# A change to a kernel

A Trainium2 kernel in raw Bass. Each change is traced through the code before it is run; then its result is given, and at the end why.

## The inputs

From the reference program:

~~~python
D_MODEL = 1024
BATCH = 1
SEQ = 512
DEPTH = 2
GRID_W = 64
CTX_LEN = 256
N_EVEN = (DEPTH + 1) // 2
N_ODD = DEPTH // 2
N_MOD = 6
ATT_WIDTH = D_MODEL // 2
HY_WIDTH = D_MODEL - ATT_WIDTH
ATT_V_DIM = 128
ATT_HEADS = ATT_WIDTH // ATT_V_DIM
ATT_QK_DIM = ATT_V_DIM // 2
Q_COLS = ATT_HEADS * 2 * ATT_QK_DIM
K_COLS = ATT_HEADS * 2 * ATT_QK_DIM
V_COLS = ATT_HEADS * ATT_V_DIM
KV_START = Q_COLS
HY_START = Q_COLS + K_COLS + V_COLS
HY_COLS = 3 * HY_WIDTH
IN_COLS = HY_START + HY_COLS
Q_BLOCK = 128
ROPE_BASE = 10000.0
HY_POS_EMB = 33
HY_FILTER_HIDDEN = 64
HY_SHORT_CONV = 3
HY_DECAY_TARGET = 1e-2
HY_FAST_DECAY_PCT = 0.3
HY_SLOW_DECAY_PCT = 1.5
HY_FILTER_STD = 0.005
POOL_WINDOWS = (2, 4, 8, 16)
POOL_GROUPS = len(POOL_WINDOWS)
POOL_GROUP_DIM = D_MODEL // POOL_GROUPS
D_FF = 4 * D_MODEL
NORM_EPS = 1e-6
SUBLN_EPS = 1e-5
LRU_WIDTH = D_MODEL
LRU_BLOCKS = 8
LRU_BLOCK_W = LRU_WIDTH // LRU_BLOCKS
CONV_W = 4
LRU_C = 8.0
MLA_HEADS = 8
QK_NOPE = 128
QK_ROPE = 64
def setup_inputs(seed=0):
    out = dict(first_inputs(seed))
    for name, value in second_inputs(seed + 1).items():
        if name != "x":
            out[name + "_2"] = value
    return out
def setup_inputs(seed=0):
    import zlib
    import numpy as np
    out = dict(_drawn_inputs(seed))
    spreads = {}
    factors = {'norm1_g': 3.292,
     'mix_b_out': 6.543,
     'lam_q1': 7.462,
     'lam_k1': 3.005,
     'lam_q2': 8.0,
     'lam_k2': 6.724,
     'subln_g': 5.003,
     'hy_conv_b': 8.0,
     'hy_pos_b1': 8.0,
     'hy_freq1': 8.0,
     'hy_pos_b2': 7.807,
     'hy_freq2': 8.0,
     'pool_scale': 4.847,
     'conv_b_2': 4.994,
     'lru_ba_2': 47.095,
     'lru_bx_2': 21.934,
     'q_norm_g_2': 8.0,
     'kv_norm_g_2': 8.0,
     'final_norm_g_2': 26.456}
    for name, (base, spread) in spreads.items():
        noise = np.random.default_rng([zlib.crc32(name.encode()), seed]).standard_normal(out[name].shape)
        drawn = base * np.exp(spread * noise) if base else spread * noise
        out[name] = jnp.asarray(drawn.astype(out[name].dtype))
    for name, factor in factors.items():
        out[name] = (out[name] * factor).astype(out[name].dtype)
    return out
~~~

## The kernel

This version passes the check below. Parts that the changes do not touch are left out, as marked.

~~~python
import math
import numpy as np
import concourse.bass as bass
from concourse import mybir
D, T, C = 1024, 512, 256
P = 128
KD = D // P
FF = 4 * D
F2 = -(-8 * D // (3 * 256)) * 256
SLOT = 2048
RING = 3
ADA_COLS = 384
# ... lines 13 to 18 stand in the diff
KEYS1 = T + C
POOL = (2, 4, 8, 16)
# ... lines 21 to 50 left out
class Stage:
    def __init__(self, index, name, slots, kt, mt):
        self.index, self.name, self.slots, self.kt, self.mt = index, name, slots, kt, mt
        self.outs = {"k": 4, "v": 6, "gateup": 1, "down": 0, "out2": 0}.get(name, mt)
        self.staged = name not in ("gate_b", "qkv", "gate_a", "gateup", "down", "out2")
# ... lines 56 to 61 stand in the diff
        st = Stage(i, *s)
        st.slot0, st.evac0, st.staged0, st.taken0 = slot, evac, staged, taken
        slot += st.slots
        evac += st.slots * st.outs
# ... lines 66 to 79 stand in the diff
    def __init__(self, index, st, shift, apart):
        self.index, self.st, self.g0 = index, st, st.slot0
        self.buf, self.col = shift
        self.apart = apart
class Signal:
    def __init__(self, nc, ctx, name, step=1):
        self.sem = ctx.enter_context(nc.semaphore(name))
        self.step, self.raised, self.seen = step, 0, {}
    def next(self, me, n=1):
        self.seen[me.name] = self.seen.get(me.name, 0) + n
        return self.seen[me.name] * self.step
# ... lines 91 to 93 left out
        self.done = Signal(nc, ctx, f"{name}_done")
    def count(self, ins, sig):
        sig.raised += 1
        self.last = (sig, sig.raised)
        return ins
    def own(self):
        sig, n = self.last
        return sig.sem, n * sig.step
def build(nc, a, out):
# ... lines 103 to 105 left out
    stages = make_stages()
    ctx = ExitStack()
    with ctx:
        base0 = (nc.sbuf_base + 31) // 32 * 32
        total = (nc.sbuf_bytes_remaining - 64) // 4
        ctx.enter_context(nc.sbuf_tensor("slab", [P, total], f32))
# ... lines 112 to 120 left out
        xh = place("x_hi", [P, KD, T], f32r)
        xl = place("x_lo", [P, KD, T], f32r)
        raw_at = cursor[0]
        raw = place("w_raw", [P, RING, SLOT])
# ... lines 125 to 127 left out
        small = place("small", [P, 8, T])
        big_at = cursor[0]
        big = place("big", [P, 32, T])
# ... lines 131 to 134 left out
        rstd = place("rstd", [P, T])
        sq = place("squares", [P, 2, T])
        t1 = place("t1", [P, T])
        ones = place("ones", [P, P])
        ident = place("ident", [P, P])
        causal = place("causal", [P, P])
        acc = place("ada_acc", [P, ADA_COLS])
        vec = place("vec", [P, VEC_N])
        mods = place("mods", [P, 2, 48])
# ... lines 144 to 149 left out
        cols = place("cols", [P, 32])
# ... lines 151 to 160 left out
        lamp, eps6, eps5, lame, neglam, postg = (cols[:, 0:2], cols[:, 2:3], cols[:, 3:4], cols[:, 4:6],
# ... lines 162 to 166 left out
        ps = ctx.enter_context(nc.psum_tensor("psum", [P, 8, T], f32))
        def B(i, n=T):
            return ps[:, i, 0:n]
        def V(name, j=0, n=1, p=P):
            return vec[0:p, VEC[name][0] + j:VEC[name][0] + j + n]
        signals = {}
        def S(name, step=1):
            if name not in signals:
                signals[name] = Signal(nc, ctx, name, step)
            return signals[name]
        def L(name):
            return S(name, 16)
        w_loaded = [L("w_loaded%d" % r) for r in range(RING)]
# ... lines 180 to 203 stand in the diff
            (hybrid[0][0], (0, 0), False), (hybrid[0][5], (0, 24), True),
            (hybrid[1][0], (1, 0), False), (hybrid[1][5], (1, 24), True)))]
# ... lines 206 to 226 left out
        LRU_W = small[:, 0:4, :].rearrange("p a t -> p (a t)").rearrange("p (g n) -> p g n", g=16)
        steps1 = [(hd, q) for hd in range(HEADS1) for q in range(T // P)]
        def rows1(n):
# ... lines 230 to 238 stand in the diff
        def _(eng):
            me = engines["sync"]
            me.e = eng
            def load(dst, src, sig):
                me.count(eng.dma_start(dst, src).then_inc(L(sig).sem, 16), L(sig))
            def load_first_ada(n):
                b = n % ADA_DEEP
                if n >= ADA_DEEP:
# ... lines 247 to 256 stand in the diff
                eng.dma_start(ada_w[:, half, :], a["ada%d" % layer][2 * c + half]).then_inc(ada_loaded[half].sem, 16)
            def load_slot(st, s):
                g = st.slot0 + s
                if g >= RING:
                    eng.wait_ge(slot_done.sem, g - RING + 1)
                eng.dma_start(raw[:, g % RING, 0:st.floats], a["w%d" % st.index][s]).then_inc(w_loaded[g % RING].sem, 16)
                if g >= 2:
                    before, b = slots[g - 2]
                    for layer, c, n, half in before.ada.get(b, []):
                        load_ada(layer, c, n, half)
            def load_stage(st, first=0):
                for s in range(first, st.slots):
                    load_slot(st, s)
# ... lines 270 to 277 left out
            for n in range(2, CTX_ADA_N):
                load_first_ada(n)
            load(big[:, 28:30, :], a["rope1"].rearrange("b p t -> p b t"), "rope1_loaded")
# ... lines 281 to 289 stand in the diff
            load(small[0:33, 6, 0:64], a["pos_w1"], "filter_loaded")
            load(extra[0:33, 0, :], a["pos_z"], "filter_loaded")
# ... lines 292 to 305 stand in the diff
            load_slot(mlp1[0], 3)
            load(small[:, 4, :].bitcast(i32), a["pos2"], "pos2_loaded")
            for st in mlp1:
                load_stage(st, 4 if st is mlp1[0] else 0)
            load_slot(mlp2[0], 0)
            load_slot(mlp2[0], 1)
            eng.wait_ge(slot_done.sem, stages[9].slot0)
# ... lines 313 to 341 left out
        def _(eng):
            me = engines["tensor"]
            me.e = eng
            mm = nc.tensor.matmul
# ... lines 346 to 357 left out
            def slot(st, s, x_h, x_l, wait_k=None, x_read=None):
# ... lines 359 to 382 left out
                            ins.then_inc(x_read.sem, 1)
                ins.then_inc(slot_done.sem, 1)
            def next_k(k):
                eng.wait_ge(x_ready.sem, x_ready.next(me))
# ... lines 387 to 393 stand in the diff
                for kk in range(KD):
                    at = kk % 4 * ADA_COLS
                    ins = mm(dst, sc2[:, kk, :], w_of(kk // 4)[:, at:at + ADA_COLS], start=kk == 0, stop=kk == KD - 1)
                ins.then_inc(ada_cols.sem, 1)
            def turn(at, rows):
                for t in range(3):
                    ins = mm(ps[:, 7, at + 2 * t:at + 2 * t + 2], rows[0:2, t * P:(t + 1) * P], ident[0:2, 0:2],
                             start=True, stop=True)
                return ins
# ... lines 403 to 414 stand in the diff
                    mm(B(6), ones[:], t1[:], start=True, stop=False)
                    mm(B(6), eps_ones[:], first_sum, start=False, stop=True)
                    ins = mm(B(5), ones[:], first_sum, start=True, stop=True)
# ... lines 418 to 420 left out
            def shift_columns(site):
                eng.wait_ge(S("shift_summed").sem, site.index + 1)
# ... lines 423 to 425 left out
            def products(st, x_h, x_l, first_waits=True):
                site = site_of.get(st.slot0)
                for s in range(st.slots):
                    if site and s == 0:
# ... lines 430 to 433 left out
                        shift_columns(site)
# ... lines 435 to 443 stand in the diff
                        products(st, xh, xl, first_waits=n == 0)
# ... lines 445 to 454 left out
            eng.wait_ge(L("ident_loaded").sem, L("ident_loaded").next(me))
            me.count(mm(ps[:, 7, 0:2], ones[0:64, :], lamp[0:64, :], start=True, stop=True).then_inc(S("lam_sums").sem, 1), S("lam_sums"))
# ... lines 457 to 459 left out
            for n in range(CTX_ADA_N):
                eng.wait_ge(ada_used.sem, n + 1)
                ins = turn(8 + 6 * n, first_rows[:, n, :])
            me.count(ins.then_inc(S("ada_turned").sem, 1), S("ada_turned"))
# ... lines 464 to 469 left out
            def scores1(n):
                hd, q = steps1[n]
                for c in range(2):
                    eng.wait_ge(S("exp1").sem, max(0, 2 * (n - 1) + c + 1))
                    r = slice(64 * c, 64 * c + 64)
                    mm(ps[:, 2 * c, :], big[r, hd, q * P:(q + 1) * P], KT1[r, hd, 0:T], start=True, stop=True)
# ... lines 476 to 504 stand in the diff
            eng.wait_ge(S("sines").sem, S("sines").next(me))
            me.count(mm(ps[0:64, 1, :], small[0:64, 6, 64:128], extra[0:64, 1, :], start=True, stop=True).then_inc(S("pos_out").sem, 1), S("pos_out"))
# ... lines 507 to 518 left out
            eng.wait_ge(L("dft_loaded").sem, L("dft_loaded").next(me, 2))
# ... lines 520 to 524 left out
            for n in range(16):
                which, part, f = n // 8, n // 4 % 2, n % 4
                eng.wait_ge(S("spectrum_out").sem, max(0, n - 3))
                for t in range(4):
# ... lines 529 to 539 stand in the diff
                for j in range(4):
                    mm(B(4 + j), big[:, 8 + f, j * P:(j + 1) * P], big[:, f, :], start=f == 0, stop=False)
                    ins = mm(B(4 + j), big[:, 12 + f, j * P:(j + 1) * P], small[:, 4 + f, :], start=False, stop=f == 3)
# ... lines 543 to 547 left out
            eng.wait_ge(L("pool_loaded").sem, L("pool_loaded").next(me, 2))
            for n in range(KD):
# ... lines 550 to 552 left out
                for k in range(2):
                    at = (2 * g + k) * 256 + m * P
# ... lines 555 to 558 left out
            for l in range(2):
# ... lines 560 to 590 left out
                def scores2(i):
                    n, pair, hd, q = n0 + i, i // 8, i % 8 // 4, i % 4
# ... lines 593 to 637 left out
        def _(eng):
# ... lines 639 to 643 left out
                eng.wait_ge(S("root_used").sem, max(0, S("root_ready").raised))
# ... lines 645 to 651 left out
                me.count(act(rstd[:, 0:n], B(6, n), ACT.Sqrt, bias=eps, scale=1.0 / width).then_inc(S("root_ready").sem, 1), S("root_ready"))
# ... lines 653 to 660 left out
            def tile_part(m, site=None):
                before = sum_added.seen.get("scalar", 0)
                if site is merged:
# ... lines 664 to 666 left out
                    act(sq[:, 1, :] if m else t1[:], h[:, m, :], ACT.Square,
                        scale=V("final_g", m)).then_inc(part_squared.sem, 1)
# ... lines 669 to 676 left out
            def root(site=None):
                eng.wait_ge(S("root_used").sem, S("root_ready").raised)
                eng.wait_ge(S("ssq_ready").sem, S("ssq_ready").next(me))
                me.count(act(rstd[:], B(6), ACT.Sqrt, bias=eps12[:] if site is merged else eps6,
                             scale=1.0 / D).then_inc(S("root_ready").sem, 1), S("root_ready"))
# ... lines 682 to 698 left out
            def split_hi(g):
                st = slots[g][0]
                r = g % RING
                eng.wait_ge(w_loaded[r].sem, 16 * (g // RING + 1))
                act(wh[:, r, 0:st.floats], raw[:, r, 0:st.floats], ACT.Copy).then_inc(w_hi_ready.sem, 1)
# ... lines 704 to 724 left out
            def angle_sine(st, s):
                if st is mlp1[1] and s in (2, 4):
                    eng.wait_ge(S("angles2").sem, S("angles2").next(me))
                    at = small[:, 5 if s == 2 else 6, :]
# ... lines 729 to 784 left out
            stage(mixed[1], lambda s, o, r, dst: act(
                dst[:, 0:T if o < 2 else C], B(2 * r + o) if o < 2 else B(4 + 2 * r + o - 2, C), ident_f,
                bias=V("mix_b_in", 4 + 2 * s + o % 2)))
# ... lines 788 to 790 left out
            def exps1(n):
                for c in range(2):
# ... lines 793 to 799 left out
                    me.count(act(dst, ps[:, 2 * c:2 * c + 2, :].rearrange("p a t -> p (a t)")[:, 0:KEYS1],
# ... lines 801 to 806 stand in the diff
                    exps1(n + 1)
                eng.wait_ge(S("turns1").sem, n + 1)
                if q == 0:
                    eng.wait_ge(S("values1").sem, max(0, hd))
                me.count(act(small[:, 0:6, q * P:(q + 1) * P],
# ... lines 812 to 826 stand in the diff
                eng.wait_ge(*me.own())
# ... lines 828 to 834 left out
            me.count(act(sq[0:1, 0, :], ps[0:1, 6, :], ACT.Copy, scale=V("dft_scale", p=1)).then_inc(S("nyquist_read").sem, 1), S("nyquist_read"))
            eng.wait_ge(*me.own())
            for n in range(16):
# ... lines 838 to 842 left out
                elif f == 0:
                    ins = act(dst, B(n % 4), ACT.Copy, scale=V("dft_scale"))
                else:
# ... lines 846 to 853 stand in the diff
                evacuate(mixed[4], s, lambda s, o, r, dst: act(dst, B(2 * r + o), ident_f, bias=bias_out[:, 2 * s + o:2 * s + o + 1]))
                for m in (2 * s, 2 * s + 1):
                    eng.wait_ge(staging_used.sem, mixed[4].staged0 + m + 1)
# ... lines 857 to 865 left out
            for l in range(2):
                scaled_his(sites[2 + 2 * l])
                stage(hybrid[l][0], lru_in)
                def lru_gates(t):
# ... lines 870 to 872 left out
                    me.count(act(big[:, 28, :], B(4), ACT.Sigmoid, bias=V("ba%d" % l, t)).then_inc(me.done.sem, 1), me.done)
# ... lines 874 to 917 left out
                eng.wait_ge(S("root_used").sem, S("root_ready").raised)
# ... lines 919 to 944 left out
        def _(eng):
# ... lines 946 to 948 left out
            def inverse_root(n=T):
                eng.wait_ge(S("root_ready").sem, S("root_ready").next(me))
                me.count(v.reciprocal(rstd[:, 0:n], rstd[:, 0:n]).then_inc(me.done.sem, 1), me.done)
                eng.wait_ge(*me.own())
# ... lines 953 to 1010 left out
                me.count(v.tensor_copy(cols[:, 31:32], cols[:, 30:31]).then_inc(S("root_used").sem, 1), S("root_used"))
# ... lines 1012 to 1043 left out
            def split_lo(g):
                st = slots[g][0]
                r, n = g % RING, st.floats
                eng.wait_ge(w_hi_ready.sem, g + 1)
                v.tensor_tensor(wl[:, r, 0:n], raw[:, r, 0:n], wh[:, r, 0:n].bitcast(f32), ALU.subtract).then_inc(w_split.sem, 1)
# ... lines 1049 to 1066 left out
            def ada_products(layer, n, half):
                c = sc2[:, :, 0] if layer < 2 else V("c_2", 0, 8)
# ... lines 1069 to 1079 stand in the diff
                    else:
                        me.count(ins.then_inc(ada_read.sem, 1), ada_read)
                        eng.wait_ge(*me.own())
# ... lines 1083 to 1106 stand in the diff
                    me.count(v.tensor_copy(sq[:, 0, :], small[:, 4, :].bitcast(i32)).then_inc(me.done.sem, 1), me.done)
                    eng.wait_ge(*me.own())
                    me.count(v.tensor_scalar(small[:, 7, :], sq[:, 0, :], 0.0, None, ALU.is_equal).then_inc(me.done.sem, 1), me.done)
                    eng.wait_ge(*me.own())
                    me.count(v.tensor_scalar(sq[:, 0, :], sq[:, 0, :], V("inv_freq"), None, ALU.mult).then_inc(me.done.sem, 1), me.done)
                    eng.wait_ge(*me.own())
                    me.count(reduce_angle(small[:, 5, :], sq[:, 0, :], 0.25, t1[:]).then_inc(S("angles2").sem, 1), S("angles2"))
                    eng.wait_ge(*me.own())
                if st is mlp1[1] and s == 3:
                    me.count(reduce_angle(small[:, 6, :], sq[:, 0, :], 0, t1[:]).then_inc(S("angles2").sem, 1), S("angles2"))
                    eng.wait_ge(*me.own())
                if st is mlp1[1] and s == 5:
                    eng.wait_ge(S("sines2").sem, S("sines2").next(me, 2))
                    me.count(v.tensor_scalar(small[:, 6, :], small[:, 6, :], V("rope_sign"), None, ALU.mult).then_inc(me.done.sem, 1), me.done)
# ... lines 1121 to 1218 left out
            eng.wait_ge(S("ada_turned").sem, S("ada_turned").next(me))
            turned = ps[:, 7, 8:8 + 6 * CTX_ADA_N].rearrange("p (m b) -> p m b", b=2)
            me.count(v.tensor_tensor(mods[:, 0, 0:3 * CTX_ADA_N], turned[:, :, 0], V("ada_b0", 0, 3 * CTX_ADA_N), ALU.add).then_inc(me.done.sem, 1), me.done)
            eng.wait_ge(*me.own())
            me.count(v.tensor_tensor(modc[:], turned[:, :, 1], V("ada_b0", 0, 3 * CTX_ADA_N), ALU.add).then_inc(me.done.sem, 1), me.done)
# ... lines 1224 to 1253 left out
            me.count(v.tensor_tensor(neglam, lame[:, 1:2], lame[:, 0:1], ALU.subtract).then_inc(me.done.sem, 1), me.done)
# ... lines 1255 to 1257 left out
            me.count(v.tensor_scalar(postg, V("subln_g"), 1.0 - LAM_INIT, None, ALU.mult).then_inc(me.done.sem, 1), me.done)
# ... lines 1259 to 1271 left out
            eng.wait_ge(L("rope1_loaded").sem, L("rope1_loaded").next(me))
            eng.wait_ge(L("vbias_loaded").sem, L("vbias_loaded").next(me))
# ... lines 1274 to 1279 stand in the diff
                    if o < 2:
# ... lines 1281 to 1291 stand in the diff
                    dst = big[:, 16 + j, :] if j < 8 else t1[:]
                    def conv(x, q):
# ... lines 1294 to 1298 left out
                                                    ALU.mult, ALU.add), q, wait=True)
                        if j >= 8:
# ... lines 1301 to 1306 stand in the diff
                for c in range(2):
                    at = 2 * (n % 2) + c
                    eng.wait_ge(S("scores1").sem, S("scores1").next(me))
                    me.count(v.reduce_max(rowmax[:, at:at + 1], ps[:, 2 * c:2 * c + 2, :].rearrange("p a t -> p (a t)")[:, 0:KEYS1], AX).then_inc(me.done.sem, 1), me.done)
                    eng.wait_ge(*me.own())
                    me.count(v.tensor_scalar(negmax[:, at:at + 1], rowmax[:, at:at + 1], -(64 ** -0.5), None, ALU.mult).then_inc(S("negmax1").sem, 1), S("negmax1"))
                    eng.wait_ge(*me.own())
            def combine1(n):
                at = 2 * (n % 2)
                eng.wait_ge(S("exp1").sem, S("exp1").next(me, 2))
                me.count(v.reciprocal(rsum[:, at:at + 2], sums[:, at:at + 2]).then_inc(me.done.sem, 1), me.done)
                eng.wait_ge(*me.own())
                me.count(v.tensor_tensor(rsum[:, at + 1:at + 2], rsum[:, at + 1:at + 2], neglam, ALU.mult).then_inc(me.done.sem, 1), me.done)
                eng.wait_ge(*me.own())
                me.count(v.tensor_scalar(rows1(n), rows1(n), rsum[:, at:at + 1], None, ALU.mult).then_inc(me.done.sem, 1), me.done)
                eng.wait_ge(*me.own())
# ... lines 1323 to 1345 stand in the diff
                                        ALU.mult, ALU.add).then_inc(me.done.sem, 1), me.done)
# ... lines 1347 to 1349 left out
            eng.wait_ge(L("filter_loaded").sem, L("filter_loaded").next(me, 5))
            for t in range(4):
                eng.wait_ge(S("taps").sem, S("taps").next(me))
                bank = 2 + 2 * (t % 2)
                me.count(v.tensor_tensor(t1[:], B(bank), small[:, t, :], ALU.mult).then_inc(me.done.sem, 1), me.done)
                eng.wait_ge(*me.own())
                me.count(v.tensor_tensor(sq[:, 1, :], B(bank + 1), small[:, t, :], ALU.mult).then_inc(me.done.sem, 1), me.done)
                eng.wait_ge(*me.own())
                if t == 0:
                    me.count(v.memset(sq[0:1, 1, :], 0.0).then_inc(me.done.sem, 1), me.done)
                    eng.wait_ge(*me.own())
                me.count(v.tensor_tensor(big[:, 8 + t, :], t1[:], sq[:, 1, :], ALU.add).then_inc(me.done.sem, 1), me.done)
# ... lines 1362 to 1371 stand in the diff
            eng.wait_ge(*me.own())
            for f in range(4):
# ... lines 1374 to 1376 left out
                me.count(v.tensor_tensor(sq[:, 1, :], us, kr, ALU.mult).then_inc(me.done.sem, 1), me.done)
# ... lines 1378 to 1380 left out
                me.count(v.tensor_tensor(us, us, sq[:, 1, :], ALU.add).then_inc(me.done.sem, 1), me.done)
# ... lines 1382 to 1384 left out
                if f == 0:
                    me.count(v.tensor_copy(us[0:1], t1[0:1, :]).then_inc(me.done.sem, 1), me.done)
                    eng.wait_ge(*me.own())
                    me.count(v.memset(t1[0:1, :], 0.0).then_inc(me.done.sem, 1), me.done)
# ... lines 1389 to 1396 stand in the diff
                eng.wait_ge(*me.own())
# ... lines 1398 to 1413 stand in the diff
            eng.wait_ge(L("pool_loaded").sem, L("pool_loaded").next(me, 2))
            Z = PAD
            for k in range(KD):
                g = k // 2
                row = pads[:, 0, :]
                me.count(v.scalar_tensor_tensor(row[:, Z:Z + T], h[:, k, :], gain[:, k:k + 1], rstd[:], ALU.mult, ALU.mult).then_inc(me.done.sem, 1), me.done)
                eng.wait_ge(*me.own())
                me.count(v.tensor_scalar(row[:, Z:Z + T], row[:, Z:Z + T], mods[:, 1, k:k + 1], None, ALU.add).then_inc(me.done.sem, 1), me.done)
                eng.wait_ge(*me.own())
                cur, nxt, half = row, 1, 0
# ... lines 1424 to 1439 left out
                me.count(v.tensor_tensor(big[:, k, :], t1[:], row[:, Z:Z + T], ALU.subtract).then_inc(S("pooled").sem, 1), S("pooled"))
# ... lines 1441 to 1443 left out
            for n in range(KD):
# ... lines 1445 to 1447 left out
                eng.wait_ge(*me.own())
# ... lines 1449 to 1461 stand in the diff
                        j = 2 * s + o
                        dst = big[:, j, :]
                        def conv4(x, q):
# ... lines 1465 to 1472 left out
                            me.count(v.tensor_copy(cols[:, 28:29], cols[:, 30:31]).then_inc(S("conv_ready").sem, 1), S("conv_ready"))
# ... lines 1474 to 1573 left out
                    eng.wait_ge(*me.own())
# ... lines 1575 to 1581 stand in the diff
            for k in range(KD):
                me.count(v.scalar_tensor_tensor(h[:, k, :], h[:, k, :], V("final_norm_g", k), rstd[:],
# ... lines 1584 to 1588 left out
def columns(x):
    x = np.asarray(x, np.float32).reshape(-1)
    full = np.zeros(-(-x.size // P) * P, np.float32)
# ... lines 1592 to 1630 left out
        for half in range(2):
# ... lines 1632 to 1639 left out
        both = np.stack([gate.reshape(D, F2 // P, P), up.reshape(D, F2 // P, P)], 2).reshape(D, 2 * F2)
        for half in range(2):
            ws += [both[:, half * F2:(half + 1) * F2], i["w_ffn_out_2"][n][half * F2 // 2:(half + 1) * F2 // 2]]
    for n, (w, (name, slots, kt, mt)) in enumerate(zip(ws, _STAGES)):
# ... lines 1644 to 1676 left out
        .reshape(2, P, 384) for q in range(4)]) for n in range(2)]))
# ... lines 1678 to 1693 left out
~~~

## The check

Each version is built for the chip and then run in the instruction-level simulator with its race detector on. The run must end, and the outputs must be finite and agree with the reference within bounds. A version can fail by a data race, a semaphore race, a deadlock, NaN or inf, wrong values, a read of memory that it has not written, or a refusal by the build. The simulator fills memory that was never written with NaN and refuses most reads of bytes that still belong to an earlier tile. The race detector takes semaphore waits and drains, with what follows from them, as order. Queue order serves between TensorE's matmuls and transposes, except in the row-tile case below; on another engine it does not order a compute instruction's write after an earlier compute instruction's read, whatever the distance. It also counts as data races, when nothing orders them, two engines on one PSUM bank and 32-partition quadrant, reads included; two matmuls from different row tiles of one tiling mode into one bank and quadrant; and two Pool instructions in which different Q7 cores both read or both write the same 16 partitions, the cores being counted from each operand's start partition. A wait on an engine's compute instruction covers its earlier compute instructions. Most reads of SBUF or PSUM bytes last written under another tensor's name are refused, padding included.

## Change 1, to the kernel above

~~~diff
--- before.py
+++ after.py
@@ -13,6 +13,7 @@
 ADA_N = 6 * D // ADA_COLS
 ADA_DEEP = 4
 CTX_ADA_N = -(-2 * D // ADA_COLS)
+LATE_N = ADA_N - CTX_ADA_N
 HALF1 = FF // P // 2
 HALF2 = F2 // P // 2
 HEADS1, HEADS2 = 4, 8
@@ -56,6 +57,7 @@
         self.takes = {"gateup": 1, "down": 1, "out2": 2}.get(name, 0)
         self.floats = kt * mt * P
         self.ada = {}
+        self.cols = {}
 def make_stages():
     stages, slot, evac, staged, taken = [], 0, 0, 0, 0
     for i, s in enumerate(_STAGES):
@@ -66,14 +68,26 @@
         staged += st.slots * st.outs if st.staged else 0
         taken += st.slots * st.takes
         stages.append(st)
+    halves = [(0, CTX_ADA_N + n, n, half) for n in range(LATE_N) for half in range(2)]
+    for (i, s), count in zip(((0, 0), (0, 1), (1, 0), (1, 1), (2, 0), (2, 1)) + tuple((3, s) for s in range(5)),
+                             (1, 1, 1, 1, 4, 4, 2, 2, 2, 1, 1)):
+        stages[i].ada[s] = halves[:count]
+        del halves[:count]
+    assert not halves
+    stages[2].cols = {0: (0, 1), 1: (2, 3)}
+    stages[3].cols = {0: (4, 5), 1: (6,), 2: (7,), 3: (8,), 5: (9,)}
     for n, first in enumerate((5, 9, 18)):
         section = [(st, s) for st in stages[first:first + 4] for s in range(st.slots)]
-        halves = [(n + 1, c, n * ADA_N + c, half) for c in range(ADA_N) for half in range(2)]
+        halves = [(n + 1, c, LATE_N + n * ADA_N + c, half) for c in range(ADA_N) for half in range(2)]
         for st, s in section:
             take = 2 if len(section) == 2 * ADA_N and st.index == first + 1 and s in (2, 5) else 1
             if halves:
                 st.ada[s] = halves[:take]
                 del halves[:take]
+        for (st, s), (after, t) in zip(section, section[1:]):
+            full = tuple(n for layer, c, n, half in st.ada.get(s, ()) if half)
+            if full:
+                after.cols[t] = full
         assert not halves and not section[-1][0].ada.get(section[-1][1])
     return stages
 class Site:
@@ -180,24 +194,22 @@
         w_hi_ready, w_split = S("w_hi_ready"), S("w_split")
         slots = [(st, s) for st in stages for s in range(st.slots)]
         taken, hid_hi_ready = S("taken"), S("hid_hi_ready")
-        def ada_before(st, s):
-            if st.slot0 + s == 0:
-                return []
-            before, b = slots[st.slot0 + s - 1]
-            return before.ada.get(b, [])
+        def acc_of(n):
+            return sq[:, 0, 0:ADA_COLS] if n < LATE_N and n % 2 else acc[:, :]
+        def ada_place(n):
+            return (0, CTX_ADA_N + n) if n < LATE_N else ((n - LATE_N) // ADA_N + 1, (n - LATE_N) % ADA_N)
         slot_done = S("slot_done")
         evacuated = S("evacuated")
         staging_used = S("staging_used")
         x_ready = S("x_ready")
         ada_loaded = [L("ada_loaded0"), L("ada_loaded1")]
         first_rows = small[0:2, 0:6, 0:ADA_COLS]
-        late_loaded = L("late_ada_loaded")
         first_loaded = [L("first_loaded%d" % b) for b in range(ADA_DEEP)]
         first_w = big[:, 4:28, :].rearrange("p a t -> p (a t)").rearrange("p (b h n) -> p b h n", b=ADA_DEEP, h=2)
         ada_used, acc_ready, ada_cols = S("ada_used"), S("acc_ready"), S("ada_cols")
         ada_read, ada_stored = S("ada_read"), S("ada_stored")
         mixed, mlp1, mlp2 = stages[0:5], stages[5:9], stages[9:13]
-        apart = (0, 1, mixed[4].slot0, mixed[4].slot0 + 1)
+        apart = (0, 1)
         hybrid = [stages[13:22], stages[22:31]]
         sites = [Site(n, *x) for n, x in enumerate((
             (mlp1[0], (0, 24), True), (mlp2[0], (1, 24), False),
@@ -230,9 +242,6 @@
             e = big[:, 24:27, :] if n % 2 == 0 else extra[:, 0:3, :]
             return e.rearrange("p a t -> p (a t)")[:, 0:KEYS1]
         other1 = extra[:, 3:6, :].rearrange("p a t -> p (a t)")[:, 0:KEYS1]
-        late_after, late_spectra = [1, 4, 6, 9, 12, 14], [3, 7, 11, 15]
-        late_n = CTX_ADA_N + len(late_after)
-        assert late_n + len(late_spectra) == ADA_N
         pads = small[:, 0:4, :].rearrange("p a t -> p (a t)")[:, 0:3 * (T + 2 * PAD)].rearrange("p (b n) -> p b n", b=3)
         block = ctx.enter_context(nc.Block())
         @block.sync
@@ -247,10 +256,6 @@
                     eng.wait_ge(ada_cols.sem, n - ADA_DEEP + 1)
                 for half in range(2):
                     eng.dma_start(first_w[:, b, half, :], a["ada0"][2 * n + half]).then_inc(first_loaded[b].sem, 16)
-            def load_late_ada(n):
-                eng.wait_ge(ada_cols.sem, n)
-                for half in range(2):
-                    eng.dma_start(raw[:, half, 0:4 * ADA_COLS], a["ada0"][2 * n + half]).then_inc(late_loaded.sem, 16)
             def load_ada(layer, c, n, half):
                 if n:
                     eng.wait_ge(ada_read.sem, 2 * n + half - 1)
@@ -281,9 +286,8 @@
             load(big[:, 30, :], a["v_bias"], "vbias_loaded")
             for st in mixed[:4]:
                 load_stage(st)
-            eng.wait_ge(slot_done.sem, mixed[4].slot0)
-            for n in range(CTX_ADA_N, late_n + 1):
-                load_late_ada(n)
+            load_slot(mixed[4], 0)
+            load_slot(mixed[4], 1)
             eng.wait_ge(S("head1").sem, HEADS1)
             load(big[:, 0:4, :], a["dft_cos"].rearrange("(k p) t -> p k t", p=P), "dft_loaded")
             load(big[:, 4:8, :], a["dft_sin"].rearrange("(k p) t -> p k t", p=P), "dft_loaded")
@@ -292,14 +296,9 @@
             load(small[0:64, 6, 64:128], a["pos_w2"], "filter_loaded")
             load(small[0:64, 4:6, :], a["pos_w3"].rearrange("p (a n) -> p a n", a=2), "filter_loaded")
             load(small[:, 0:4, :], a["decay"].rearrange("(k p) t -> p k t", p=P), "filter_loaded")
-            for n in range(late_n + 1, late_n + 2):
-                load_late_ada(n)
             eng.wait_ge(S("taps").sem, 4)
             load(small[:, 4:8, :], a["dft_sin_back"].rearrange("(k p) t -> p k t", p=P), "dft_back_loaded")
-            for n in range(late_n + 2, ADA_N):
-                load_late_ada(n)
-            eng.wait_ge(ada_cols.sem, ADA_N)
-            load_stage(mixed[4])
+            load_stage(mixed[4], 2)
             load_slot(mlp1[0], 0)
             load_slot(mlp1[0], 1)
             load_slot(mlp1[0], 2)
@@ -387,7 +386,8 @@
             def ada_columns(n):
                 eng.wait_ge(acc_ready.sem, n + 1)
                 for j in range(3):
-                    ins = mm(ps[:, 7, j:j + 1], acc[:, j * P:(j + 1) * P], ones[:, 0:1],
+                    at = 3 * (n % 2) + j
+                    ins = mm(ps[:, 7, at:at + 1], acc_of(n)[:, j * P:(j + 1) * P], ones[:, 0:1],
                              start=True, stop=True)
                 ins.then_inc(ada_cols.sem, 1)
             def ada_rows(dst, w_of):
@@ -403,12 +403,6 @@
             def first_ada(n):
                 eng.wait_ge(first_loaded[n % ADA_DEEP].sem, 32 * (n // ADA_DEEP + 1))
                 ada_rows(ps[0:2, n, 0:ADA_COLS], lambda half: first_w[:, n % ADA_DEEP, half, :])
-            def late_ada(n):
-                eng.wait_ge(ada_used.sem, n)
-                if n > CTX_ADA_N:
-                    turn(ADA_COLS, acc)
-                eng.wait_ge(late_loaded.sem, 32 * (n - CTX_ADA_N + 1))
-                ada_rows(ps[0:2, 7, 0:ADA_COLS], lambda half: raw[:, half, :])
             def row_sums(site=None):
                 eng.wait_ge(sum_added.sem, sum_added.next(me, 2 * (KD - 1) if site is merged else KD - 1))
                 if site is merged:
@@ -435,9 +429,8 @@
                         slot(st, s, *unscaled(site), next_part, x_used)
                     else:
                         slot(st, s, x_h, x_l, next_k if s == bool(site) and first_waits else None)
-                    for layer, c, n, half in ada_before(st, s):
-                        if half:
-                            ada_columns(n)
+                    for n in st.cols.get(s, ()):
+                        ada_columns(n)
             def mlp(section):
                 for n, st in enumerate(section):
                     if st.kt == KD:
@@ -476,29 +469,31 @@
                     me.count(mm(ps[:, 2 * c + 1, 0:C], big[r, hd, q * P:(q + 1) * P],
                                            KT1[r, hd, T:KEYS1], start=True, stop=True).then_inc(S("scores1").sem, 1), S("scores1"))
             eng.wait_ge(S("proj1_ready").sem, S("proj1_ready").next(me))
+            def values1(hd):
+                eng.wait_ge(S("turned1").sem, 4 * hd + 4)
+                eng.wait_ge(S("head1").sem, hd)
+                for j in range(KEYS1 // P):
+                    ins = mm(B(6), big[:, 10 + j, hd * P:(hd + 1) * P], small[:, j, :], start=j == 0, stop=j == 5)
+                me.count(ins.then_inc(S("values1").sem, 1), S("values1"))
+            def osum1():
+                eng.wait_ge(S("osq1").sem, S("osq1").next(me))
+                me.count(mm(B(7), ones[:], sq[:, 0, :], start=True, stop=True).then_inc(S("osum1").sem, 1), S("osum1"))
             scores1(0)
             for n, (hd, q) in enumerate(steps1):
                 if n + 1 < len(steps1):
                     scores1(n + 1)
+                if hd and q == 0:
+                    values1(hd - 1)
+                if hd and q == 1:
+                    osum1()
                 eng.wait_ge(S("weights1").sem, S("weights1").next(me))
                 eng.wait_ge(S("turned1").sem, max(0, n))
                 for j in range(KEYS1 // P):
                     ins = nc.tensor.transpose(ps[:, 4 + j // 4, (j % 4) * P:(j % 4 + 1) * P],
                                               rows1(n)[:, j * P:(j + 1) * P], ident[:])
                 me.count(ins.then_inc(S("turns1").sem, 1), S("turns1"))
-                if n in late_after:
-                    if hd:
-                        eng.wait_ge(S("head1").sem, hd)
-                    late_ada(CTX_ADA_N + late_after.index(n))
-                if q == T // P - 1:
-                    eng.wait_ge(S("turned1").sem, n + 1)
-                    eng.wait_ge(S("head1").sem, max(0, hd))
-                    for j in range(KEYS1 // P):
-                        ins = mm(B(6), big[:, 10 + j, hd * P:(hd + 1) * P], small[:, j, :], start=j == 0, stop=j == 5)
-                    me.count(ins.then_inc(S("values1").sem, 1), S("values1"))
-                    eng.wait_ge(S("osq1").sem, S("osq1").next(me))
-                    eng.wait_ge(ada_used.sem, CTX_ADA_N + sum(m < n for m in late_after))
-                    me.count(mm(B(7), ones[:], sq[:, 0, :], start=True, stop=True).then_inc(S("osum1").sem, 1), S("osum1"))
+            values1(HEADS1 - 1)
+            osum1()
             eng.wait_ge(L("filter_loaded").sem, L("filter_loaded").next(me, 5))
             eng.wait_ge(S("head1").sem, HEADS1)
             me.count(mm(ps[0:64, 0, :], small[0:33, 6, 0:64], extra[0:33, 0, :], start=True, stop=True).then_inc(S("pos_out").sem, 1), S("pos_out"))
@@ -529,11 +524,6 @@
                     src = small[:, t, :] if which else big[:, 8 + 4 * part + t, :]
                     ins = mm(B(n % 4), big[:, 4 * part + t, f * P:(f + 1) * P], src, start=t == 0, stop=t == 3)
                 me.count(ins.then_inc(S("spectrum").sem, 1), S("spectrum"))
-                if n in late_spectra:
-                    late_ada(late_n + late_spectra.index(n))
-            eng.wait_ge(ada_used.sem, ADA_N)
-            ins = turn(ADA_COLS, acc)
-            me.count(ins.then_inc(S("ada_turned").sem, 1), S("ada_turned"))
             eng.wait_ge(L("dft_back_loaded").sem, L("dft_back_loaded").next(me))
             for f in range(4):
                 eng.wait_ge(S("product_ready").sem, S("product_ready").next(me))
@@ -801,6 +791,15 @@
                                          ACT.Exp, bias=negmax[:, 2 * (n % 2) + c:2 * (n % 2) + c + 1], scale=64 ** -0.5,
                                          accum_out=sums[:, 2 * (n % 2) + c:2 * (n % 2) + c + 1]).then_inc(S("exp1").sem, 1), S("exp1"))
                     eng.wait_ge(*me.own())
+            def osq1(hd):
+                eng.wait_ge(S("values1").sem, hd + 1)
+                me.count(act(sq[:, 0, :], B(6), ACT.Square).then_inc(S("osq1").sem, 1), S("osq1"))
+                eng.wait_ge(*me.own())
+            def oroot1():
+                eng.wait_ge(S("osum1").sem, S("osum1").next(me))
+                eng.wait_ge(S("root_used").sem, S("root_ready").raised)
+                me.count(act(rstd[:], B(7), ACT.Sqrt, bias=eps5, scale=1.0 / P).then_inc(S("root_ready").sem, 1), S("root_ready"))
+                eng.wait_ge(*me.own())
             exps1(0)
             for n, (hd, q) in enumerate(steps1):
                 if n + 1 < len(steps1):
@@ -812,15 +811,12 @@
                                         ps[:, 4:6, :].rearrange("p a t -> p (a t)")[:, 0:KEYS1].rearrange("p (j t) -> p j t", t=P),
                                         ACT.Copy).then_inc(S("turned1").sem, 1), S("turned1"))
                 eng.wait_ge(*me.own())
-                if q == T // P - 1:
-                    eng.wait_ge(S("values1").sem, max(0, hd + 1))
-                    me.count(act(sq[:, 0, :], B(6), ACT.Square).then_inc(S("osq1").sem, 1), S("osq1"))
-                    eng.wait_ge(*me.own())
-                    eng.wait_ge(S("osum1").sem, S("osum1").next(me))
-                    roots = S("root_ready").raised
-                    eng.wait_ge(S("root_used").sem, roots)
-                    me.count(act(rstd[:], B(7), ACT.Sqrt, bias=eps5, scale=1.0 / P).then_inc(S("root_ready").sem, 1), S("root_ready"))
-                    eng.wait_ge(*me.own())
+                if hd and q == 0:
+                    osq1(hd - 1)
+                if hd and q == 1:
+                    oroot1()
+            osq1(HEADS1 - 1)
+            oroot1()
             for n in range(2):
                 eng.wait_ge(S("angles").sem, S("angles").next(me))
                 me.count(act(extra[0:64, 1 + n, :], extra[0:64, 3, :], ACT.Sin).then_inc(S("sines").sem, 1), S("sines"))
@@ -846,8 +842,6 @@
                     ins = act(dst, B(n % 4), ACT.Copy, scale=1.0 / T)
                 me.count(ins.then_inc(S("spectrum_out").sem, 1), S("spectrum_out"))
                 eng.wait_ge(*me.own())
-            split_hi(mixed[4].slot0)
-            split_hi(mixed[4].slot0 + 1)
             bias_out = V("mix_b_out", 0, 8)
             ready_root()
             for s in range(mixed[4].slots):
@@ -1069,11 +1063,11 @@
                 eng.wait_ge(ada_loaded[half].sem, 16 * (n + 1))
                 for k in range(4):
                     w = ada_w[:, half, k * ADA_COLS:(k + 1) * ADA_COLS]
-                    kk = 4 * half + k
+                    kk, to = 4 * half + k, acc_of(n)
                     if kk == 0:
-                        ins = v.tensor_scalar(acc[:], w, c[:, 0:1], None, ALU.mult)
+                        ins = v.tensor_scalar(to, w, c[:, 0:1], None, ALU.mult)
                     else:
-                        ins = v.scalar_tensor_tensor(acc[:], w, c[:, kk:kk + 1], acc[:], ALU.mult, ALU.add)
+                        ins = v.scalar_tensor_tensor(to, w, c[:, kk:kk + 1], to, ALU.mult, ALU.add)
                     if k < 3:
                         me.count(ins.then_inc(me.done.sem, 1), me.done)
                         eng.wait_ge(*me.own())
@@ -1083,24 +1077,16 @@
                 if half:
                     me.count(v.tensor_copy(cols[:, 11:12], cols[:, 30:31]).then_inc(acc_ready.sem, 1), acc_ready)
             def ada_store(layer, c, n):
-                eng.wait_ge(ada_cols.sem, ADA_N + n + 1)
-                me.count(v.tensor_tensor(mods[:, layer % 2, 3 * c:3 * c + 3], ps[:, 7, 0:3], V("ada_b%d" % layer, 3 * c, 3),
+                at = 3 * (n % 2)
+                me.count(v.tensor_tensor(mods[:, layer % 2, 3 * c:3 * c + 3], ps[:, 7, at:at + 3], V("ada_b%d" % layer, 3 * c, 3),
                                          ALU.add).then_inc(ada_stored.sem, 1), ada_stored)
             def modulation(st, s):
-                for layer, c, n, half in ada_before(st, s):
-                    if half:
-                        ada_store(layer, c, n)
+                if s in st.cols:
+                    eng.wait_ge(ada_cols.sem, CTX_ADA_N + st.cols[s][-1] + 1)
+                for n in st.cols.get(s, ()):
+                    ada_store(*ada_place(n), n)
                 for layer, c, n, half in st.ada.get(s, []):
                     ada_products(layer, n, half)
-            def late_store(c):
-                columns = ps[:, 7, ADA_COLS:ADA_COLS + 6].rearrange("p (t b) -> p t b", b=2)[:, :, 0]
-                me.count(v.tensor_tensor(mods[:, 0, 3 * c:3 * c + 3], columns, V("ada_b0", 3 * c, 3), ALU.add).then_inc(me.done.sem, 1), me.done)
-                eng.wait_ge(*me.own())
-            def late_step(n):
-                eng.wait_ge(ada_cols.sem, n + 1)
-                if n > CTX_ADA_N:
-                    late_store(n - 1)
-                v.tensor_copy(acc[0:2, :], ps[0:2, 7, 0:ADA_COLS]).then_inc(ada_used.sem, 1)
             def rotary2(st, s):
                 if st is mlp1[1] and s == 1:
                     eng.wait_ge(L("pos2_loaded").sem, L("pos2_loaded").next(me))
@@ -1274,6 +1260,7 @@
             for s in range(2):
                 for o in range(2):
                     staged(mixed[0], s, o, lambda x, q: used(rope(big[:, 2 * s + o, :], x, big[:, 28, :], big[:, 29, :]), q))
+                modulation(mixed[0], s)
             for s in range(2):
                 for o in range(4):
                     hd = 2 * s + o % 2
@@ -1281,11 +1268,13 @@
                         staged(mixed[1], s, o, lambda x, q: used(rope(KT1[:, hd, 0:T], x, big[:, 28, :], big[:, 29, :]), q))
                     else:
                         staged(mixed[1], s, o, lambda x, q: used(v.tensor_copy(KT1[:, hd, T:KEYS1], x[:, 0:C]), q))
+                modulation(mixed[1], s)
             for s in range(2):
                 for o in range(6):
                     c = slice(s * 256, s * 256 + 256)
                     staged(mixed[2], s, o, lambda x, q: used(
                         v.tensor_tensor(big[:, 10 + o, c], x[:, 0:256], big[:, 30, c], ALU.add), q))
+                modulation(mixed[2], s)
             for s in range(6):
                 for o in range(2):
                     j = 2 * s + o
@@ -1301,6 +1290,7 @@
                             me.count(v.tensor_tensor(big[:, 12 + j, :], big[:, 12 + j, :], t1[:], ALU.mult).then_inc(me.done.sem, 1), me.done)
                             eng.wait_ge(*me.own())
                     staged(mixed[3], s, o, conv)
+                modulation(mixed[3], s)
             me.count(v.tensor_copy(cols[:, 29:30], cols[:, 30:31]).then_inc(S("proj1_ready").sem, 1), S("proj1_ready"))
             eng.wait_ge(*me.own())
             def max1(n):
@@ -1323,23 +1313,24 @@
                 me.count(v.scalar_tensor_tensor(rows1(n), other1, rsum[:, at + 1:at + 2], rows1(n),
                                                             ALU.mult, ALU.add).then_inc(S("weights1").sem, 1), S("weights1"))
                 eng.wait_ge(*me.own())
+            def head1(hd):
+                inverse_root()
+                me.count(v.tensor_tensor(t1[:], B(6), rstd[:], ALU.mult).then_inc(me.done.sem, 1), me.done)
+                eng.wait_ge(*me.own())
+                me.count(v.tensor_scalar(t1[:], t1[:], postg, None, ALU.mult).then_inc(S("root_used").sem, 1), S("root_used"))
+                eng.wait_ge(*me.own())
+                me.count(v.tensor_copy(xh[:, hd, :], t1[:]).then_inc(S("head1").sem, 1), S("head1"))
+                eng.wait_ge(*me.own())
+                me.count(v.tensor_tensor(xl[:, hd, :], t1[:], xh[:, hd, :].bitcast(f32), ALU.subtract).then_inc(x_ready.sem, 1), x_ready)
+                eng.wait_ge(*me.own())
             max1(0)
             for n, (hd, q) in enumerate(steps1):
                 combine1(n)
                 if n + 1 < len(steps1):
                     max1(n + 1)
-                if n - 1 in late_after:
-                    late_step(CTX_ADA_N + late_after.index(n - 1))
-                if q == T // P - 1:
-                    inverse_root()
-                    me.count(v.tensor_tensor(t1[:], B(6), rstd[:], ALU.mult).then_inc(me.done.sem, 1), me.done)
-                    eng.wait_ge(*me.own())
-                    me.count(v.tensor_scalar(t1[:], t1[:], postg, None, ALU.mult).then_inc(S("root_used").sem, 1), S("root_used"))
-                    eng.wait_ge(*me.own())
-                    me.count(v.tensor_copy(xh[:, hd, :], t1[:]).then_inc(S("head1").sem, 1), S("head1"))
-                    eng.wait_ge(*me.own())
-                    me.count(v.tensor_tensor(xl[:, hd, :], t1[:], xh[:, hd, :].bitcast(f32), ALU.subtract).then_inc(x_ready.sem, 1), x_ready)
-                    eng.wait_ge(*me.own())
+                if hd and q == 2:
+                    head1(hd - 1)
+            head1(HEADS1 - 1)
             for n in range(2):
                 eng.wait_ge(S("pos_out").sem, S("pos_out").next(me))
                 me.count(v.tensor_scalar(extra[0:64, 4, :], ps[0:64, n, :], V("freq%d" % (n + 1), p=64), fb[0:64, n:n + 1],
@@ -1362,10 +1353,6 @@
                 eng.wait_ge(*me.own())
                 me.count(v.tensor_tensor(big[:, 12 + t, :], t1[:], sq[:, 1, :], ALU.subtract).then_inc(S("taps_used").sem, 1), S("taps_used"))
                 eng.wait_ge(*me.own())
-            for n in range(late_n, ADA_N):
-                late_step(n)
-            eng.wait_ge(S("ada_turned").sem, S("ada_turned").next(me))
-            late_store(ADA_N - 1)
             eng.wait_ge(S("nyquist_read").sem, S("nyquist_read").next(me))
             eng.wait_ge(S("spectrum_out").sem, S("spectrum_out").next(me, 16))
             me.count(v.tensor_copy(big[0:1, 28, :], sq[0:1, 0, :]).then_inc(me.done.sem, 1), me.done)
@@ -1389,8 +1376,6 @@
                     eng.wait_ge(*me.own())
                 me.count(v.tensor_tensor(ur, ur, t1[:], ALU.subtract).then_inc(S("product_ready").sem, 1), S("product_ready"))
                 eng.wait_ge(*me.own())
-            split_lo(mixed[4].slot0)
-            split_lo(mixed[4].slot0 + 1)
             for j in range(4):
                 eng.wait_ge(S("conv_out").sem, S("conv_out").next(me))
                 me.count(v.scalar_tensor_tensor(t1[:], big[:, 20 + j, :], V("hy_bias", j), B(4 + j), ALU.mult, ALU.add).then_inc(me.done.sem, 1), me.done)
@@ -1398,16 +1383,17 @@
                 me.count(v.tensor_tensor(t1[:], t1[:], big[:, 16 + j, :], ALU.mult).then_inc(me.done.sem, 1), me.done)
                 eng.wait_ge(*me.own())
                 split(xh[:, 4 + j, :], xl[:, 4 + j, :], t1[:])
+            eng.wait_ge(ada_stored.sem, LATE_N)
             gains(gain[:, :], mods[:, 0, 32:40], V("norm2_g0", 0, 8))
             add_out(mixed[4], (0, 16), sites[0])
             scale_tiles(sites[0])
             def pool_gains():
-                eng.wait_ge(ada_stored.sem, 6)
+                eng.wait_ge(ada_stored.sem, LATE_N + 6)
                 gains(gain[:, :], mods[:, 1, 8:16], V("norm1_g1", 0, 8))
                 me.count(v.memset(pads[:, 0, :], 0.0).then_inc(me.done.sem, 1), me.done)
                 eng.wait_ge(*me.own())
             mlp(mlp1, (0, 40), pool_gains)
-            eng.wait_ge(ada_stored.sem, ADA_N)
+            eng.wait_ge(ada_stored.sem, LATE_N + ADA_N)
             me.count(v.tensor_tensor(gainc[:], mods[:, 1, 16:24], V("pool_scale", 0, 8), ALU.mult).then_inc(me.done.sem, 1), me.done)
             eng.wait_ge(*me.own())
             inverse_root()
@@ -1449,13 +1435,13 @@
                 part_sum(n, sites[1])
             scale_tiles(sites[1])
             def merged_gains():
-                eng.wait_ge(ada_stored.sem, ADA_N + 6)
+                eng.wait_ge(ada_stored.sem, LATE_N + ADA_N + 6)
                 gains(gain[:, :], mods[:, 0, 8:16], V("final_g", 0, 8))
             def last_gains():
                 pass
             mlp(mlp2, (1, 40), merged_gains, merged)
             for l in range(2):
-                eng.wait_ge(ada_stored.sem, (2 + l) * ADA_N)
+                eng.wait_ge(ada_stored.sem, LATE_N + (2 + l) * ADA_N)
                 scale_tiles(sites[2 + 2 * l])
                 for s in range(4):
                     for o in range(2):
@@ -1575,7 +1561,7 @@
                 add_out2(hybrid[l][4], l, sites[3 + 2 * l])
                 scale_tiles(sites[3 + 2 * l])
                 def lru_gains():
-                    eng.wait_ge(ada_stored.sem, 2 * ADA_N + 6)
+                    eng.wait_ge(ada_stored.sem, LATE_N + 2 * ADA_N + 6)
                     gains(gain[:, :], mods[:, 1, 8:16])
                 mlp(hybrid[l][5:], (l, 40), last_gains if l else lru_gains, None if l else sites[4])
             inverse_root()
~~~

### Trace

**Step 1. The hunks in order.**
- Constants: `LATE_N = ADA_N - CTX_ADA_N` = 16 - 6 = 10.
- `Stage.cols`, `make_stages`: 20 late halves go to stages 0 to 3. Column reads go to stages 2 and 3. Later sections are renumbered by 10.
- `acc_of`, `ada_place`: odd late n accumulate in `sq[:, 0, 0:384]`. `late_loaded` goes, and `apart` loses two entries.
- Sync: `load_late_ada` goes. The first two slots of `mixed[4]` load early.
- TensorE: `ada_columns` alternates columns 0 to 2 and 3 to 5 of bank 7. `late_ada` goes. `values1` and `osum1` move into the next head.
- ScalarE: `osq1` and `oroot1` are delayed likewise. Two explicit `split_hi` calls go.
- VectorE: products go into `acc_of(n)`, `modulation` is called in stages 0 to 3, `head1` is delayed, `late_step` and `late_store` go, and the `ada_stored` thresholds shift.

**Step 2. Distribution of halves.** The counts 1,1,1,1,4,4,2,2,2,1,1 sum to 20, so `assert not halves` holds. n0 spans slots 0 and 1, n1 spans slots 2 and 3, slot 4 has n2 and n3, and slot 5 has n4 and n5. Slots 6, 7 and 8 have n6, n7 and n8, and n9 spans slots 9 and 10. Columns follow in slots 4 (0,1), 5 (2,3), 6 (4,5), 7 (6), 8 (7), 9 (8) and 11 (9). Every column read comes in a later slot than its second half.

**Step 3. Can sync and VectorE block each other?** `load_slot(g)` loads the halves of slot g-2. At g=2 it loads n0 half 0 without a read wait. At g=6 it first issues weight slot 6, then n2 and n3. n3 half 0 waits `ada_read` ≥ 2·3+0-1 = 5, raised when VectorE finishes n2 half 0 in slot 4. That point waits `ada_cols` ≥ 6+1+1 = 8, which TensorE reaches after slot 4 with weights already loaded. At g=7, n5 half 0 waits 9, which is n4 half 0 in slot 5. Last, n9 half 1 is loaded at g=12 by `load_slot(mixed[4], 0)`, waiting 18, and slot 8 reaches that count. No cycle appears.

**Step 4. Is an accumulator overwritten before TensorE reads it?** n2 reuses `acc` after n0: `modulation` in slot 4 waits 8, so columns 0 and 1 are finished. n3 likewise follows n1 in `sq`. Slot 5 waits 10 before n4 and n5, and slot 6 waits 12 before n6. n7 writes `sq` in slot 7 after n5's count 12. n9 starts in slot 9, after column 7 was awaited in slot 8. At the next section n=10 uses `acc` after column 8. All closed by `eng.wait_ge(ada_cols.sem, CTX_ADA_N + st.cols[s][-1] + 1)`.

**Step 5. Bank 7 between TensorE and VectorE.** Column 2 overwrites columns 0 to 2 of the bank after `acc_ready` ≥ 3. That increment follows the stores of n0 and n1 on VectorE, and a wait covers earlier instructions of that engine. Column 4 waits 5, after stores 2 and 3. Column 9 waits 10, after store 8. VectorE reads only after the last listed column of its slot, and TensorE's next column needs the following `acc_ready`. The pair is ordered both ways.

**Step 6. Bank 7 between TensorE and ScalarE.** `mixed[1]` evacuates `B(4 + 2 * r + o - 2, C)`: with r=1 and o=3 that is bank 7. Column 0 comes after slot 4 and waits only `acc_ready` ≥ 1, set back in slot 1. That wait does not cover ScalarE's slot 3 read. Column 1 waits 2, which follows it. Ordering for column 0 therefore rests on the evacuation wait inside `slot`, whose lines are left out, as is the bank choice of the six "v" outputs. This remains an open risk, not a finding; stage 1 being kept free of columns agrees with its use of bank 7.

**Step 7. Does anyone else use `sq[:, 0]` in stages 0 to 3?** n1 is live across slot 3, where `rope` runs. The bodies of `rope` and most of `conv` are left out, so their temporaries cannot be read. The shown users come either before the stages (squares) or after `proj1_ready` (`osq1`). The matmul operand is 384 of 512 columns of SBUF, cut into three 128-column pieces, which is legal. `ada_w`'s placement is also unseen; its shown loads wait on `ada_read` from the second n on.

**Step 8. Delayed attention tail.** At n=4 TensorE runs `scores1(5)`, then `values1(0)` with `turned1` ≥ 4, met by ScalarE's step 3. ScalarE's step 4 waits `values1` ≥ 1 before overwriting `small`, then squares bank 6. At n=5 `osum1` waits that square, and `oroot1` reads bank 7. VectorE at n=6 needs `scores1(7)`; TensorE reaches it after `weights1` of 5 and `exp1` of 6, both already done, since ScalarE issues `exps1(6)` in its step 5. Then `head1(0)` takes `root_ready`. At n=8 `values1(1)` waits `head1` ≥ 1. A middle trip is free of a cycle.

**Step 9. Last trip and reuse.** After the loops, `values1(3)`, `osq1(3)`, `osum1`, `oroot1`, `head1(3)` chain in turn. Bank 6 is rewritten only after `head1`, which follows both ScalarE's square and VectorE's product. Bank 7 is rewritten after the next `osq1`, which follows the root's own wait. `sq[:, 0]` is rewritten after the `osum1` wait. `root_used` rises once per head, matching `root_ready`.

**Step 10. Removed pieces.** The final `turn` and its second `ada_turned` increment go together with VectorE's wait on it. `late_loaded`, the late steps' `ada_used` waits and their increments vanish together. `mixed[4]` slots 12 and 13 wait `slot_done` 10 and 11, so raw ring places 0 and 1 are free. Their splits pass to the common path once `apart` drops them; that path is left out, but it serves most other slots.

**Step 11. Numbers and targets.** `ada_place(0)` gives (0,6), so `mods[:, 0, 18:21]`, and n9 ends at column 48; the first six cover 0 to 18. `ada_stored` ≥ 10 precedes the norm2 gains. Layer 1 starts at 10 and needs 16 for its first six, matching `LATE_N + 6`. The later thresholds gain the same 10. `first_ada` supplies six `ada_cols`, so base `CTX_ADA_N` is right. `acc_of` and `ada_place` are defined before use.

**Step 12. Weighing.** Printed waits close the loads, accumulators, bank 7 stores and attention tail. The riskiest new access is the odd accumulator in `sq[:, 0]`: the `ada_cols` wait in `modulation` closes its reuse, while `rope`'s temporaries are unseen. Next is column 0 against ScalarE's bank 7 read, which would be a data race if `slot` does not wait. No printed line establishes a failure, so a pass is forecast, with a race as the main alternative.

Verdict before the run: it passes the check (chance of passing: 66 in 100).

### Result

The version failed with a data race.

~~~text
PsumBankConflict: PSUM bank conflict (core 0): PE WRITE(psum) and the earlier Activation READ(psum) both use PSUM bank 7, partitions 0-31, and nothing orders them: the earlier instruction is Activation instruction #56 and engine PE is only synchronized with Activation instructions through #51.
Prior Instruction I-12282 : ACT Activation wait:S[staging_used]>=10 out=[dt.float32@staging_59_set+512:[[1024, 128], [1, 256]]] in=[dt.float32@psum_set+3584:[[4096, 128], [1, 256]], dt.float32@vec_67_set+231:[[502, 128], [1, 1]], 1, 0] func=ActivationFunctionType.Identity  update:S[evacuated]++1
Current Instruction I-1358 :  PE Matmult wait:S[acc_ready]>=1 out=[dt.float32@psum_set+3584:[[4096, 128], [1, 1]]] in=[dt.float32@ones_63_set:[[128, 128], [1, 1]], dt.float32@ada_acc_66_set:[[384, 128], [1, 128]]] start_tensor_calc=True stop_tensor_calc=True tile_size=(128, 128) tile_position=(0, 0) 
~~~

## Trying a fix

Step 6 found this race. PE column 0 waits `acc_ready` ≥ 1, but Activation #56, the bank 7 read with `staging_used` ≥ 10, is stage 1's last evacuation and PE is synchronized only through #51. The repair is a wait for `evacuated` ≥ `mixed[2].evac0`, 4 + 8 = 12.

~~~diff
--- before.py
+++ after.py
@@ -430,4 +430,6 @@
                     else:
                         slot(st, s, x_h, x_l, next_k if s == bool(site) and first_waits else None)
+                    if st.index == 2 and s == 0:
+                        eng.wait_ge(evacuated.sem, st.evac0)
                     for n in st.cols.get(s, ()):
                         ada_columns(n)
~~~

Every stage 1 evacuation now precedes column 0, and the later columns follow in TensorE's queue. The twelve evacuations need only slots 0 to 3, already issued, and VectorE waits for no column before slot 4, so no cycle appears. The risks left are a "v" output in bank 7, whose bank choice is left out, and unseen users of `sq[:, 0]` or of the weight ring, which this first race may have hidden. Chance of passing: 73 in 100.

The patched version passed the check.

The pass confirms that the wait orders slot 3's bank 7 read before column 0; the patched version was not run on a chip. It cures the fault with no surplus order, since the twelfth evacuation is the read itself. It gives up the overlap of column 0 with the end of that evacuation. The risks that the forecast named in left-out lines raised no report in this run.

## Why change 1 failed

Deciding rule: two engines on one PSUM bank and 32-partition quadrant must be ordered, reads included, whatever the columns. The check and the Trainium skill's PSUM page agree. On a chip an overlap raises `PSUM_COLLISION`, and an early column would also overwrite values still unread; whether timing makes them meet is not run.

Before the change the late steps wrote bank 7 only in attention and the spectra, behind TensorE's wait on `proj1_ready`, which VectorE raises after its staged work of stages 0 to 3.

The trace in hindsight. Step 6 had the exact pair: "That wait does not cover ScalarE's slot 3 read." It then left it as "an open risk, not a finding" and took stage 1's lack of columns as reassurance, trusting that `slot` might wait for the evacuation.

The printed banks speak against that: `B(2 * r + o)` and `B(4 + 2 * r + o - 2, C)` change with r, so a slot likely waits for the slot two before it, not for the one just before. The step also noted that column 1's wait of 2 follows the read, which left column 0 as the one access with no printed order.

Step 12 then ranked `sq[:, 0]` as the riskiest access and forecast a pass because no printed line proved a failure, although no printed wait ordered this pair. The patched version keeps that accumulator and passes, so that suspicion was unfounded. The recounted numbers of steps 2 to 4 and 11 hold.

To carry over. When a matmul is moved to where another engine may still be reading the same PSUM bank and quadrant, name the last such read and check that the first matmul, not only a later one, is ordered after it, by a wait on the reading engine or through a third engine that has itself waited for the read.
